# A change to a kernel

A Trainium2 kernel in raw Bass. Each change is traced through the code before it is run; then its result is given, and at the end why.

## The inputs

From the reference program:

~~~python
D_MODEL = 1024
BATCH = 1
SEQ = 512
DEPTH = 1
DEC_BATCH = 1
DEC_SEQ = 32
PAST_LEN = 512
CHUNK = 64
LEFT_CHUNKS = 8
BAND_LEFT = LEFT_CHUNKS * CHUNK
BAND = BAND_LEFT + CHUNK
N_HEADS_A = 8
HEAD_DIM_A = 64
D_ATTN = N_HEADS_A * HEAD_DIM_A
REL_CLIP = 128
N_REL = REL_CLIP + CHUNK
N_HEADS_B = 8
HEAD_DIM_B = 64
D_RWKV = N_HEADS_B * HEAD_DIM_B
DECAY_RANK = 64
ICLR_RANK = 64
GATE_RANK = 128
SHIFT_COLS = 3 * D_RWKV + DECAY_RANK + ICLR_RANK + GATE_RANK
N_BRANCH = 2
PROJ_COLS = 3 * D_ATTN + SHIFT_COLS + N_BRANCH * D_MODEL
D_FF = -(-8 * D_MODEL // (3 * 256)) * 256
RMS_EPS = 1e-6
GN_EPS = 64e-5
NEG_INF = -1e30
kernel_name = 'chunk_hybrid_stream_step'
_drawn_inputs = setup_inputs
def setup_inputs(seed: int = 0) -> dict:
    key = jax.random.key(seed)
    ks = iter(jax.random.split(key, 40))
    nrm = lambda shape, s: jax.random.normal(next(ks), shape, jnp.float32) * s
    W = min(BAND_LEFT, PAST_LEN)
    return {
        'x_prompt': nrm((BATCH, SEQ, D_MODEL), 1.0),
        'x_sample': nrm((DEC_BATCH, DEC_SEQ, D_MODEL), 1.0),
        'cache_attn_k': nrm((DEPTH, DEC_BATCH, W, N_HEADS_A, HEAD_DIM_A), 1.0),
        'cache_attn_v': nrm((DEPTH, DEC_BATCH, W, N_HEADS_A, HEAD_DIM_A), 1.0),
        'state_wkv': nrm((DEPTH, DEC_BATCH, N_HEADS_B, HEAD_DIM_B, HEAD_DIM_B), 0.5),
        'state_shift': nrm((DEPTH, DEC_BATCH, SHIFT_COLS), 1.0),
        'c_prompt': nrm((BATCH, D_MODEL), 1.0),
        'c_sample': nrm((DEC_BATCH, D_MODEL), 1.0),
        'w_ada': nrm((DEPTH, D_MODEL, 6 * D_MODEL), 0.5 * D_MODEL ** -0.5),
        'b_ada': nrm((DEPTH, 6 * D_MODEL), 0.02),
        'g_norm': 1.0 + nrm((DEPTH, 2, D_MODEL), 0.05),
        'w_in': nrm((DEPTH, D_MODEL, PROJ_COLS), D_MODEL ** -0.5),
        'rel_bias': nrm((DEPTH, N_HEADS_A, N_REL), 0.5),
        'mu': jax.random.uniform(next(ks), (DEPTH, SHIFT_COLS), jnp.float32),
        'w0': nrm((DEPTH, D_RWKV), 0.5),
        'w_decay_up': nrm((DEPTH, DECAY_RANK, D_RWKV), 0.5 * DECAY_RANK ** -0.5),
        'a0': nrm((DEPTH, D_RWKV), 0.5),
        'w_iclr_up': nrm((DEPTH, ICLR_RANK, D_RWKV), 0.5 * ICLR_RANK ** -0.5),
        'w_rg_up': nrm((DEPTH, GATE_RANK, D_RWKV), GATE_RANK ** -0.5),
        'k_k': 0.85 + nrm((DEPTH, D_RWKV), 0.1),
        'k_a': 1.0 + nrm((DEPTH, D_RWKV), 0.1),
        'r_k': nrm((DEPTH, N_HEADS_B, HEAD_DIM_B), 0.1),
        'gn_g': 1.0 + nrm((DEPTH, D_RWKV), 0.05),
        'gn_b': nrm((DEPTH, D_RWKV), 0.02),
        'w_out_attn': nrm((DEPTH, D_ATTN, D_MODEL), D_ATTN ** -0.5),
        'w_out_rwkv': nrm((DEPTH, D_RWKV, D_MODEL), D_RWKV ** -0.5),
        'w_out': nrm((DEPTH, D_MODEL, D_MODEL), D_MODEL ** -0.5),
        'w_ffn_in': nrm((DEPTH, D_MODEL, 2 * D_FF), D_MODEL ** -0.5),
        'w_ffn_out': nrm((DEPTH, D_FF, D_MODEL), D_FF ** -0.5),
        'g_final': 1.0 + nrm((D_MODEL,), 0.05),
    }
def setup_inputs(seed=0):
    import zlib
    import numpy as np
    out = dict(_drawn_inputs(seed))
    spreads = {}
    factors = {'cache_attn_k': 5.523,
     'cache_attn_v': 4.749,
     'state_wkv': 2.713,
     'state_shift': 3.541,
     'rel_bias': 5.99,
     'gn_g': 8.0,
     'gn_b': 41.46}
    for name, (base, spread) in spreads.items():
        noise = np.random.default_rng([zlib.crc32(name.encode()), seed]).standard_normal(out[name].shape)
        drawn = base * np.exp(spread * noise) if base else spread * noise
        out[name] = __import__('jax').numpy.asarray(drawn.astype(out[name].dtype))
    for name, factor in factors.items():
        out[name] = (out[name] * factor).astype(out[name].dtype)
    return out
~~~

## The kernel

This version passes the check below. Parts that the changes do not touch are left out, as marked.

~~~python
from contextlib import ExitStack, contextmanager
import concourse.bass as bass
from concourse import mybir
F32 = mybir.dt.float32
F32R = mybir.dt.float32r
ACT = mybir.ActivationFunctionType
ALU = mybir.AluOpType
AX = mybir.AxisListType.X
P = 128
KAPPA = 0.6065306597126334
RMS_EPS, GN_EPS, KK_MIN, NEG = 1e-6, 64e-5, 1e-24, -1e30
class Chain:
# ... lines 13 to 20 left out
        before = self.base + self.n
# ... lines 22 to 26 left out
def build(nc, x_prompt, x_sample, cache_k, cache_v, state_wkv, state_shift, c_prompt, c_sample, w_ada, b_ada,
# ... lines 28 to 33 left out
    L = 64
# ... lines 35 to 39 left out
    NH, DH = 8, 64
# ... lines 41 to 55 left out
    PERS, HH, HL, XT, RAW, HI, LO, ZS, E = 16512, 20224, 37760, 55296, 72832, 89216, 105600, 121984, 152736
    ADDR_EARLY = (HH, HH + 8192, HH + 16384, HH + 24576, ZS, ZS + 8192, ZS + 16384, E + 61440)
    ADDR_LATE = (E + 61440, XT, XT + 8192)
# ... lines 59 to 61 left out
    with ctx:
        def sem(name):
            return ctx.enter_context(nc.semaphore(name))
        at = lambda name, shape, offset, dt=F32: nc.alloc_sbuf_tensor_at(name, shape, dt, offset=offset)
# ... lines 66 to 68 left out
        ident, anti, ones = [at(n, [P, P], PERS + 512 * i) for i, n in enumerate(("ident", "anti", "ones"))]
# ... lines 70 to 80 left out
        xT = at("xT", [P, KD, W], XT)
        x_hi, x_lo = at("x_hi", [P, UC], XT, F32R), at("x_lo", [P, UC], XT + 8192, F32R)
# ... lines 83 to 94 left out
        strictU, inclU, sU32, iU32 = [at(n, [P, L], E + 71488 + 256 * i) for i, n in enumerate(
# ... lines 96 to 105 left out
        ada_w = [at(f"ada_w{k}", [P, UC], a) for k, a in enumerate(ADDR_EARLY)]
        ada_l = [at(f"ada_l{q}", [P, UC], a) for q, a in enumerate(ADDR_LATE)]
# ... lines 108 to 118 left out
        def made(q):
# ... lines 120 to 123 left out
            yield from row((HI, HL)[q], (
                ("ATs", 2, L), ("BDs", 4, L), ("CTs", 2, L), ("XX", 4, L), ("Pb", 2, L), ("KC", 2, P)))
            yield from row((LO, HL + 4608)[q], (("WU", 2, P), ("tk", 3, P)))
        ATs, BDs, CTs, XX, Pb, KC, WU, tk = zip(made(0), made(1))
        X, XT = [x[:, 0:2] for x in XX], [x[:, 2:4] for x in XX]
        SLOT1 = [a + 8192 + 2208 * i for a in (HI, LO, RAW) for i in range(3)]
        sets = [[at(f"{n}{q}", [P, W + (n == "E1")], a) for n, a in zip(("kt", "bh", "kh", "bl", "kl", "rt", "E1"), places)]
                for q, places in enumerate((SLOT1[0:7], [HH + 2208 * i for i in range(7)]))]
# ... lines 132 to 135 left out
        four = [at(n, [P, HP, TS], HL + 13312 + 512 * i) for i, n in enumerate(
# ... lines 137 to 175 left out
        ps = ctx.enter_context(nc.psum_tensor("ps", [P, 8, 512], F32))
# ... lines 177 to 223 left out
        sc_mm, at_ev, tk_ev, masked, cv_mm, cv_ev, x0_done = [sem(n) for n in (
            "sc_mm", "at_ev", "tk_ev", "masked", "cv_mm", "cv_ev", "x0_done")]
# ... lines 226 to 228 left out
        lev_x = [sem(f"lev_x{q}") for q in range(2)]
# ... lines 230 to 258 left out
        U_OB = U_OA + NO
        U_WO = U_OB + NO
        U_UP = U_WO + NWO
        U_DN = U_UP + NUP
        KDN = FT // 2
        U_ST, NST = U_UP + 1, NUP - 1
        NPR, NPL, NSM = 7, 3, 4
        PRODUCT_BANK = (0, 2, 0, 3, 0, 3, 0)
        SUM_BANK = {2: 4, 3: 5, 4: 6, 6: 7}
        PLAIN, SUMMED = (0, 1, 5), (2, 4, 3, 6)
        NLATE = (NSEC - 1) * KD
        NFLIP = NSEC + 1
        def late_upto(u):
            return max(0, min(NLATE, -(-NLATE * (u - 1) // 10)))
        T_QKV = 1
        T_MG = T_QKV + 2 * U_MG
        T_OA = T_MG + 2 * NG
        T_OB = T_OA + KD
        T_WO = T_OB + KD
        T_UP = T_WO + 2 * NWO
        T_DN = T_UP
        T_Y = T_DN + KD
        M_OA = U_OA
        M_OB = M_OA + 3 * NO
        M_WO = M_OB + 3 * NO
        M_UP = M_WO + NWO
        TILES = [(t * P, P) for t in range(TT)] + [(S0, TS)]
        BACK = list(range(2 * KD))
        NT, NR_ = HP * TT, 2 * HP
        part = [slice(0, DH), slice(DH, P)]
        def n_levels(n):
            return 5 if n < NT else 4
        def lev_at(n, lev):
            return 5 * (n // 2) + lev
        def bank(q, i):
# ... lines 294 to 299 stand in the diff
            b = (5, 3, 4, 0)[hp]
            return ps[:, b, 256:256 + DH], ps[:, b, 256 + DH:256 + 2 * DH]
        def operands(n):
            if n == NT:
                return [x[:, :, :].rearrange("p a c -> p (a c)") for x in four]
            hp, t = divmod(n, TT)
            c = slice(t * P, (t + 1) * P)
            q = hp % 2
            return [x[:, c] for x in (kt[q], bh[q], kh[q], rt[q], bl[q], kl[q])] + [zs[:, 2 * HP + hp, 1 + t * P:1 + (t + 1) * P]]
        A_S = (0, 6, 12, 18, 25)
        A_PV = (5, 11, 17, 24, 30)
        def head_at(p, after, late=0):
            for t, s in enumerate(A_S):
                for e in range(2):
                    if p == s + after + e + (late if t == 3 else 0):
                        return t, e
            return None
        def scored(t):
            return TILES[t][1], (t + 1) * P if t < TT else T + TS
        def prelude(eng, link, hp, k):
            q = hp % 2
            z = lambda i: zs[:, hp + i * HP, 1:W + 1]
            p1 = lambda c: par[:, c:c + 1]
            k_hp, a_hp, e1 = kk[:, hp, :], aa[:, hp, :], E1[q]
            tt, sts = eng.tensor_tensor, eng.tensor_scalar
            def at_ends(dst, src):
                ends = e1[:, L:T + 1:L].unsqueeze(2).to_broadcast([P, NCH, L])
                ch = lambda x: x[:, 0:T].rearrange("p (c l) -> p c l", l=L)
                tt(ch(dst), ch(src), ends, ALU.mult)
                return tt(dst[:, S0:W], src[:, S0:W], e1[:, W:W + 1].to_broadcast([P, TS]), ALU.mult)
            if k == 0:
                link(sts(kh[q][:, :], a_hp, p1(KAc + hp), omka[:, hp:hp + 1], ALU.mult, ALU.add))
            if k == 1:
                link(tt(kh[q][:, :], kh[q][:, :], z(1), ALU.mult))
            if k == 2:
# ... lines 335 to 369 left out
        def _(sp):
# ... lines 371 to 373 left out
            def columns(w, col, s):
                sp.dma_start(slot(s, 0, 4), w8(w)[:, 0:4, bass.ds(col, UW)]).then_inc(raw_in[s], 16)
                sp.dma_start(slot(s, 4, 8), w8(w)[:, 4:8, bass.ds(col, UW)]).then_inc(raw_in[s], 16)
# ... lines 377 to 477 left out
            def up(i, s):
                sp.wait_ge(lo_done, i - 1)
                for b in range(2):
                    sp.dma_start(slot(s, 0, 8)[:, :, b * P:b * P + P],
                                 w8(w_ffn_in)[:, :, bass.ds(i * P + (b * FF - U_UP * P), P)]).then_inc(raw_in[s], 16)
            def up_blocks(i, s):
                for m, b in enumerate((1, 0)):
                    sp.dma_start(w_raw[:, s, m * KD * P:(m + 1) * KD * P].rearrange("p (k m) -> p k m", k=KD),
                                 w8(w_ffn_in)[:, :, bass.ds(i * P + (b * FF - U_UP * P), P)]).then_inc(raw_in[s], 16)
# ... lines 487 to 497 left out
            def down_load(m, j):
                s = (U_DN + j) % 2
                for a, b in ((0, KDN // 2), (KDN // 2, KDN)):
                    sp.dma_start(dn(s, a, b), wd[:, j * KDN + a:j * KDN + b, bass.ds(m * P, P)])\
# ... lines 502 to 510 left out
            for t, (_, rows) in enumerate(TILES):
# ... lines 512 to 522 left out
        def _(pool):
# ... lines 524 to 532 left out
            def low(i, s, cols=UC):
# ... lines 534 to 536 left out
                pool.tensor_tensor(w_lo[:, s, 0:cols], w_raw[:, s, 0:cols], w_hi[:, s, 0:cols].bitcast(F32),
                                   ALU.subtract).then_inc(lo_done, 1)
            def low_in_four(i, s):
                pool.wait_ge(hi_done, i + 1)
                pool.wait_ge(unit_mm, i - 1)
                for b in range(0, UC, UC // 4):
                    ins = pool.tensor_tensor(w_lo[:, s, b:b + UC // 4], w_raw[:, s, b:b + UC // 4],
                                             w_hi[:, s, b:b + UC // 4].bitcast(F32), ALU.subtract)
# ... lines 545 to 552 left out
            def keep(m):
                for c in range(2):
                    i = pool.tensor_copy(m[part[c], :], full[part[c], c * L:(c + 1) * L])
# ... lines 556 to 613 left out
            def attn_low(hp):
                pool.wait_ge(oah_done, hp + 1)
                pool.tensor_tensor(oal[:, hp, :], oaT[:, hp, :], oah[:, hp, :].bitcast(F32), ALU.subtract)\
# ... lines 617 to 656 left out
            pool.tensor_tensor(x_lo[:, :], w_raw[:, (U_OB + 1) % 2, :], x_hi[:, :].bitcast(F32), ALU.subtract)\
                .then_inc(lo_done, 1)
            def token_low(c):
                pool.wait_ge(th_done, TH + c + 1)
                for b in range(0, 4, 2):
                    ins = pool.tensor_tensor(tl[:, b:b + 2, c, :], tq[:, c % 2, b:b + 2, :], th[:, b:b + 2, c, :].bitcast(F32),
                                             ALU.subtract)
# ... lines 664 to 669 left out
            def blocks_low(i, s):
                for p in PLAIN:
# ... lines 672 to 674 left out
                    pool.tensor_tensor(slot_of(ws_lo, p), block_source(s, p), slot_of(ws_hi, p).bitcast(F32), ALU.subtract)                        .then_inc(wslo_done, 1)
            two_by_two(pool, U_ST, NST, blocks_low)
            def down_low(i, s):
                pool.wait_ge(hi_done, i + (1 - NST))
                pool.wait_ge(unit_mm, i - (1 + NST))
                pool.tensor_tensor(w_lo[:, 1 - s, 0:KDN * P], w_raw[:, s, 0:KDN * P],
                                   w_hi[:, 1 - s, 0:KDN * P].bitcast(F32), ALU.subtract).then_inc(lo_done, 1)
            two_by_two(pool, U_DN + 2, NDN - 2, down_low)
        @block.scalar
        def _(act):
# ... lines 685 to 698 left out
            for t, (_, rows_) in enumerate(TILES):
# ... lines 700 to 712 left out
            def high(i, s, cols=UC):
# ... lines 714 to 716 left out
                act.activation(w_hi[:, s, 0:cols], w_raw[:, s, 0:cols], ACT.Copy).then_inc(hi_done, 1)
# ... lines 718 to 720 left out
            for k in range(KD):
                act.activation(hh[:, k, 0:H], xn[:, k, 0:H], ACT.Copy, scale=gsc[:, 0, k, 0:1]).then_inc(hh_done, 1)
            high(1, 1)
            act.wait_ge(xd_free, 4)
            for k in range(KD):
                act.activation(hh[:, k, H:S0], xn[:, k, H:S0], ACT.Copy, scale=gsc[:, 0, k, 0:1])
                act.activation(hh[:, k, S0:W], xn[:, k, S0:W], ACT.Copy, scale=gsc[:, 0, k, 1:2]).then_inc(hh_done, 1)
# ... lines 728 to 730 left out
            act.activation(hh[:, :, T:T + 2], mod[:, SH1:SH1 + KD, :], ACT.Copy).then_inc(hh_done, 1)
            act.wait_ge(ext_made, 1)
            act.dma_start(ext_d, rbx[:, 0:EXT]).then_inc(ext_out, 16)
            def projected(n, q, dst, done, count, func=ACT.Identity, scale=1.0):
# ... lines 735 to 738 left out
                act.activation(c, ps[:, b, T - H:T - H + 2], ACT.Copy, scale=scale).then_inc(sh_ev, 1)
# ... lines 740 to 754 left out
            def k_store(t):
# ... lines 756 to 759 left out
                act.activation(ktok[0:rows_, t % 2, :], ps[0:rows_, 4, :], ACT.Copy).then_inc(ktok_ev, 1)
# ... lines 761 to 763 left out
            for i in range(U_MG):
# ... lines 765 to 771 left out
                if i == 1:
                    act.wait_ge(ext_out, 16)
                    act.dma_start(skew_d, bass.AP(tensor=ext_d.tensor, offset=0, ap=[[0, P], [EXT, NH], [1, EXT]]))\
                       .then_inc(skew_out, 16)
                if i == 4:
                    act.wait_ge(skew_out, 16)
                    act.dma_start(bias[:, :, :], bass.AP(tensor=skew_d.tensor, offset=P - 1,
# ... lines 779 to 803 left out
            for g in range(NG):
# ... lines 805 to 819 left out
                    act.wait_ge(kkv, 1)
                    act.activation(ss8[:, :], ss8[:, :], ACT.Sqrt).then_inc(rkk, 1)
                for m in range(2):
                    if g:
                        act.wait_ge(g_out[m], 16 * g + 16)
                    projected(2 * i + m, m, gst[:, m, :], (tile_mm, unit_mm)[m], i + 1, ACT.Sigmoid)
                    if m == 0 and 1 <= g <= HP:
                        act.wait_ge(gate_mm, g)
                        if g >= 2:
                            act.wait_ge(rg_out, RG_OUT + 16 * (g - 1))
                        act.activation(halves(rg_sb[:, :]), pair(3), ACT.Copy).then_inc(rg_ev, 1)
                        act.wait_ge(rg_ev, RG_EV + g)
                        act.dma_start(g_d[2 * KD + g - 1], rg_sb[:, :]).then_inc(rg_out, 16)
                if g == NG - 2:
                    act.wait_ge(lo_done, U_OA - 1)
                    decays(0)
                if g < HP:
                    for j, (dst, b) in enumerate(((cs, W0), (aa, A0))):
                        act.wait_ge(up_mm, 2 * g + j + 1)
                        act.activation(halves(dst[:, g, :]), pair(2 + j), ACT.Sigmoid,
                                       bias=par[:, b + g:b + g + 1]).then_inc(up_ev, 1)
                if g == 4:
                    act.wait_ge(shift_mm, 1)
                    act.activation(shrow[:, :], ps[0:2 * ZT, 6, 0:P], ACT.Copy).then_inc(shift_st, 1)
                    act.wait_ge(shift_st, 1)
                    rowsof = lambda o: o[0, 0].rearrange("(t p) -> t p", p=P)
                    act.dma_start(rowsof(nshift_prompt), shrow[0:ZT, :]).then_inc(shift_out, 16)
                    act.dma_start(rowsof(nshift_sample), shrow[ZT:2 * ZT, :]).then_inc(shift_out, 16)
            act.dma_start(stv[:, :, :], state_wkv[0, 0].rearrange("(a e) v k -> (e v) a k", e=2)).then_inc(st_in, 16)
            def a_turned(n):
                q = n % 2
                act.wait_ge(sc_mm, n + 1)
                act.activation(KC[q][:, :, 0:DH], squares(bank(q, 2), 0, 2), ACT.Copy)
                act.activation(tk[q][:, :, :], bank(q, 2)[:, P:4 * P].rearrange("p (i c) -> p i c", i=3), ACT.Copy)\
                   .then_inc(tk_ev, 1)
# ... lines 855 to 861 stand in the diff
                act.activation(KC[q][:, :, DH:P], squares(bank(q, 2), 0, 2), ACT.Copy).then_inc(cv_ev, 1)
            def a_wu(n):
                q = n % 2
                act.wait_ge(wu_mm, n + 1)
                act.activation(WU[q][:, :, :], bank(q, 2)[:, 0:2 * P].rearrange("p (e c) -> p e c", e=2), ACT.Copy,
                               scale=-1.0).then_inc(wu_ev, 1)
            def a_out(n):
                (hp, t), q = divmod(n, TT), n % 2
                for c, b in enumerate((bank(q, 1), bank(q, 2)[:, 2 * L:])):
                    act.wait_ge((gm_mm, gm_dve)[c], n + 1)
                    c0 = 1 + t * P + c * L
                    act.activation(zs[:, 2 * HP + hp, c0:c0 + L], b[:, 0:L], ACT.Copy)
                    i = act.activation(NN[:, hp, 2 * t + c, :], b[:, L:2 * L], ACT.Copy)
                i.then_inc(gm_act, 1)
            def a_exp(hp, t, e):
                rows_, n = scored(t)
                act.wait_ge(s_biased, 2 * (hp * KS + t) + e + 1)
                v = s_sb[0:rows_, e, 0:n]
                act.activation(v, v, ACT.Exp, bias=rsum[0:rows_, e, 1:2], scale=-1.0, accum_out=rsum[0:rows_, e, 0:1])\
                   .then_inc(p_done, 1)
            def a_turned_p(hp, t, e):
                i = hp * KS + t
                n = (t + 1) * P if t < TT else TT * TS
                act.wait_ge(pt_mm, 2 * i + e + 1)
                if i and e == 0:
                    act.wait_ge(o_mm, i)
                if t == TT:
                    act.activation(pt_sb[0:TS, e, n:n + TS], ps[0:TS, 6 + e, n:n + TS], ACT.Copy)
                act.activation(pt_sb[:, e, 0:n], ps[:, 6 + e, 0:n], ACT.Copy).then_inc(pt_ev, 1)
            def a_values(hp, t):
                c0, rows_ = TILES[t]
                act.wait_ge(o_mm, hp * KS + t + 1)
                act.activation(oaT[:, hp, c0:c0 + rows_], ps[:, 6, 0:rows_], ACT.Copy).then_inc(o_ev, 1)
            def a_attn(u):
                hp, p = divmod(u, 32)
# ... lines 897 to 904 left out
                if p == A_PV[2]:
                    act.wait_ge(kct_mm, hp + 1)
                    act.activation(kcT[:, :], ps[:, 7, :], ACT.Copy).then_inc(kct_ev, 1)
                if p == 31:
                    act.wait_ge(o_ev, hp * KS + KS)
                    act.activation(oah[:, hp, :], oaT[:, hp, :], ACT.Copy).then_inc(oah_done, 1)
# ... lines 911 to 942 left out
            for c, b in enumerate((bank(0, 1), bank(0, 2)[:, 2 * L:])):
                i = act.activation(zs[:, 2 * HP + 2 * c:2 * HP + 2 * c + 2, 1 + S0:1 + W],
                                   b[:, 0:L].rearrange("p (a c) -> p a c", a=2), ACT.Copy)
# ... lines 946 to 957 left out
            act.activation(x_hi[:, :], w_raw[:, s, :], ACT.Copy).then_inc(hi_done, 1)
# ... lines 959 to 963 left out
            for m in range(HP):
                act.wait_ge(ob_f32, m + 1)
                act.activation(obh[:, m, :], sqy[m][:, :], ACT.Copy).then_inc(obh_done, 1)
            for k in range(KD):
                act.wait_ge(mg_f32, k + 1)
                act.activation(mgh[:, k, :], mt1[:, k, :], ACT.Copy).then_inc(mgh_done, 1)
                if k == KD // 2 - 1:
                    high(U_WO, U_WO % 2)
            def tile2(k):
# ... lines 973 to 976 left out
                act.activation(a[:, 0:T], xT[:, k, 0:T], ACT.Copy, scale=gsc[:, 1, k, 0:1])
                act.activation(a[:, S0:W], xT[:, k, S0:W], ACT.Copy, scale=gsc[:, 1, k, 1:2])
                act.activation(a[:, T:T + 2], mod[:, SH2 + k, :], ACT.Copy).then_inc(h_f32, 1)
                act.wait_ge(h_f32, k + 1)
                act.activation(hh[:, k, :], a, ACT.Copy).then_inc(hh_done, 1)
# ... lines 982 to 984 left out
            def token_high(c):
                act.wait_ge(tq_done, TQ + 4 * c + 4)
                act.activation(th[:, :, c, :], tq[:, c % 2, :, :], ACT.Copy).then_inc(th_done, 1)
            def block_high(i, s, p):
# ... lines 989 to 996 left out
                act.activation(slot_of(ws_hi, p), block_source(s, p), ACT.Copy).then_inc(wshi_done, 1)
# ... lines 998 to 1013 left out
            def kept(i, s, which):
# ... lines 1015 to 1018 left out
                act.activation(rest[:, which, :], product_out(s, p), ACT.Copy).then_inc(rest_ev, 1)
# ... lines 1020 to 1040 left out
            def down_high(i, s):
# ... lines 1042 to 1046 left out
                act.activation(w_hi[:, 1 - s, 0:KDN * P], w_raw[:, s, 0:KDN * P], ACT.Copy).then_inc(hi_done, 1)
            def act_high(c):
                act.wait_ge(prod_mm, PROD + LAST + (1 if c < KD else 5 if c < 12 else 3 if c < 14 else 7))
                act.wait_ge(act_f32, c + 1)
                act.activation(act_hi(c), a_f[:, c, :], ACT.Copy).then_inc(ah_done, 1)
# ... lines 1052 to 1068 left out
            for t, (_, rows_) in enumerate(TILES):
# ... lines 1070 to 1077 left out
        def _(dve):
# ... lines 1079 to 1086 left out
            for t, (c0, rows_) in enumerate(TILES):
# ... lines 1088 to 1111 left out
            def norm0():
# ... lines 1113 to 1117 left out
                low_part = lambda k, a, z, c: stt(hl[:, k, a:z], xn[:, k, a:z], gsc[:, 0, k, c:c + 1],
                                                  hh[:, k, a:z].bitcast(F32), ALU.mult, ALU.subtract)
# ... lines 1120 to 1135 left out
                tt(hl[:, :, T:T + 2], mod[:, SH1:SH1 + KD, :], hh[:, :, T:T + 2].bitcast(F32), ALU.subtract)\
# ... lines 1137 to 1162 left out
            for t, (_, rows_) in enumerate(TILES):
# ... lines 1164 to 1177 left out
            def shift(t, q):
                return tt(pz[:, q, :], zs[:, t, 0:W], zs[:, t, 1:W + 1], ALU.subtract)
# ... lines 1180 to 1215 left out
            for k in range(11):
                prelude(dve, link, 0, k)
                if k in (4, 6):
                    kk_scaled(2 + k // 6)
            dve.wait_ge(kk_ready, HP - 1)
            dve.wait_ge(hp_free, 1)
            def v_bonus(hp):
                dve.wait_ge(bon_mm, hp + 1)
                z = lambda i: zs[:, hp + i * HP, 1:W + 1]
                for h in range(2):
                    tt(z(1)[:, h * H:(h + 1) * H], ps[:, 1 + 3 * h, 0:H], z(2)[:, h * H:(h + 1) * H], ALU.mult)
            def v_masks(n):
                q = n % 2
                bc = lambda m, k: m[:, :].unsqueeze(1).to_broadcast([P, k, L])
                strict = strictU if n < NT else sU32
                pairs = lambda x: x.rearrange("p e (i c) -> p e i c", i=2)
                dve.wait_ge(sc_mm, n + 1)
                tt(CTs[q][:, :, :], both_heads(q, 0, 1), bc(strict, 2), ALU.mult).then_inc(ct_done, 1)
                tt(XX[q][:, :, :].rearrange("p (i e) c -> p e i c", i=2), pairs(both_heads(q, 1, 2)),
                   nM0[:, :, :].unsqueeze(1).to_broadcast([P, 2, 2, L]), ALU.mult).then_inc(masked, 1)
                dve.wait_ge(masked, n + 1)
                tt(XX[q][:, :, :], XX[q][:, :, :], bc(dg2, 4), ALU.add).then_inc(x0_done, 1)
            def v_reads(n):
                q = n % 2
                incl = inclU if n < NT else iU32
                pairs = lambda x: x.rearrange("p e (i c) -> p e i c", i=2)
                dve.wait_ge(at_ev, n + 1)
                tt(BDs[q][:, :, :].rearrange("p (i e) c -> p e i c", i=2), pairs(both_heads(q, 3, 2)),
                   incl[:, :].unsqueeze(1).unsqueeze(1).to_broadcast([P, 2, 2, L]), ALU.mult)
            def v_level_p(n, lev):
                q = n % 2
                dve.wait_ge(lev_p_mm[q], lev_at(n, lev) + 1)
                tt(Pb[q][:, :, :], squares(bank(q, 2), 4, 2), lmask[:, lev, :].unsqueeze(1).to_broadcast([P, 2, L]),
                   ALU.mult).then_inc(lev_p[q], 1)
            def v_level_x(n, lev):
# ... lines 1251 to 1263 stand in the diff
                dve.wait_ge(gm_mm, n + 1)
                for c, b in enumerate((bank(q, 0), bank(q, 2))):
                    c0 = t * P + c * L
                    tt(zs[:, hp, 1 + c0:1 + c0 + L], b[:, 0:L], rt[hp % 2][:, c0:c0 + L], ALU.add)
                    i = stt(MT[:, hp, 2 * t + c, :], dg2[:, :], e1[:, c0 + L:c0 + L + 1], b[:, L:2 * L], ALU.mult, ALU.add)
                i.then_inc(gm_dve, 1)
            HUGE = 3.0e38
            def low_of(out, x, y, first, low):
                return dve.tensor_tensor_reduce(out=out, in0=x, in1=y, scale=-1.0, scalar=first, op0=ALU.add, op1=ALU.min,
                                                accum_out=low)
            def v_scores(hp, t, e):
                rows_, n = scored(t)
                i = hp * KS + t
                dve.wait_ge(s_mm, i + 1)
                if i:
                    dve.wait_ge(pt_mm, 2 * i - 1 + e)
                b = lambda m0, m1: bias[0:rows_, hp * 2 + e, m0:m1]
                s = lambda a, z: s_sb[0:rows_, e, a:z]
                low = rsum[0:rows_, e, 1:2]
                if t < TT:
                    low_of(s(0, n), ps[0:rows_, 6 + e, 0:n], b(T - n, T), HUGE, low).then_inc(s_biased, 1)
                else:
                    dve.wait_ge(own_ev, 2 * hp + e + 1)
                    link(low_of(s(0, P), ps[0:rows_, 6 + e, 0:P], b(0, P), rsum[0:rows_, e, 3:4], low))
                    low_of(s(P, T), ps[0:rows_, 6 + e, P:T], b(0, T - P), low, low).then_inc(s_biased, 1)
            def v_own(hp, e):
                dve.wait_ge(own_mm, 2 * hp + e + 1)
                if hp:
                    dve.wait_ge(pt_mm, 2 * hp * KS)
                low_of(s_sb[0:TS, e, T:T + TS], ps[0:TS, 7, e * TS:(e + 1) * TS],
                       bias[0:TS, hp * 2 + e, T - P:T - P + TS], HUGE, rsum[0:TS, e, 3:4]).then_inc(own_ev, 1)
            def v_scale(hp, t, e):
                rows_, n = scored(t)
                i = 2 * (hp * KS + t) + e + 1
                dve.wait_ge(p_done, i)
# ... lines 1299 to 1365 left out
            for c, b in enumerate((bank(0, 0), bank(0, 2))):
# ... lines 1367 to 1409 left out
            for m in range(HP + 1):
# ... lines 1411 to 1416 left out
                if m:
                    dve.wait_ge(obh_done, m)
                    tt(obl[:, m - 1, :], sqy[m - 1][:, :], obh[:, m - 1, :].bitcast(F32), ALU.subtract)\
                        .then_inc(ob_done, 1)
            def merged_low(i):
                dve.wait_ge(mgh_done, i + 1)
                tt(mgl[:, i, :], mt1[:, i, :], mgh[:, i, :].bitcast(F32), ALU.subtract).then_inc(mg_done, 1)
# ... lines 1424 to 1439 left out
            def residual(q, k, gt):
                g = lambda s: mod[:, bass.ds(k + gt, 1), s:s + 1].rearrange("p a b -> p (a b)")
# ... lines 1442 to 1446 left out
            def token_sums(c):
# ... lines 1448 to 1451 left out
                tt(t1, b12, b11, ALU.subtract).then_inc(tq_done, 1)
                tt(t3, b12, b22, ALU.subtract).then_inc(tq_done, 1)
                dve.wait_ge(tq_done, TQ + 4 * c + 1)
                tt(t2, b22, t1, ALU.subtract).then_inc(tq_done, 1)
                dve.wait_ge(tq_done, TQ + 4 * c + 3)
                tt(t4, b21, t2, ALU.subtract).then_inc(tq_done, 1)
            for k in range(KD):
# ... lines 1459 to 1468 left out
                tt(hl[:, k, :], a, hh[:, k, :].bitcast(F32), ALU.subtract).then_inc(h2_done, 1)
# ... lines 1470 to 1474 left out
            def raw_sums(i, s):
# ... lines 1476 to 1479 left out
                tt(block_source(s, 3), a21, a11, ALU.subtract).then_inc(wsum_done, 1)
                tt(block_source(s, 4), a21, a22, ALU.add).then_inc(wsum_done, 1)
            def second_sums(i, s):
# ... lines 1483 to 1488 left out
                tt(block_source(s, 6), raw_block(s, 0, 1), s2, ALU.subtract).then_inc(wsum_done, 1)
            def block_low(i, s, p):
                dve.wait_ge(wshi_done, i * NPR + (WSHI + p + 1 - U_ST * NPR))
                tt(slot_of(ws_lo, p), block_source(s, p), slot_of(ws_hi, p).bitcast(F32), ALU.subtract).then_inc(dlo_done, 1)
# ... lines 1493 to 1496 left out
            def activated(i):
                k = i - U_UP
                a = a_f[:, k, :] if isinstance(k, int) else a_f[:, bass.ds(k, 1), :].rearrange("p a c -> p (a c)")
# ... lines 1500 to 1551 left out
            def act_low(c):
                dve.wait_ge(ah_done, c + 1)
                tt(al[:, c, :], a_f[:, c, :], act_hi(c).bitcast(F32), ALU.subtract).then_inc(act_done, 1)
            def first_down_low(i, s):
                dve.wait_ge(hi_done, i + 1 - NST)
                tt(w_lo[:, 1 - s, 0:KDN * P], w_raw[:, s, 0:KDN * P], w_hi[:, 1 - s, 0:KDN * P].bitcast(F32), ALU.subtract)                    .then_inc(lo_done, 1)
# ... lines 1558 to 1606 left out
        def _(pe):
            def mm(out, lhsT, rhs, start=True, stop=True):
                return pe.matmul(out, lhsT, rhs, start=start, stop=stop)
# ... lines 1610 to 1617 left out
            for t, (_, rows_) in enumerate(TILES):
# ... lines 1619 to 1633 left out
            def rstd_spread():
                pe.wait_ge(diag_done, KS)
                for t, (c0, rows_) in enumerate(TILES):
                    for a, z in ((c0, min(c0 + rows_, H)), (max(c0, H), c0 + rows_)):
                        if a < z:
                            ins = mm(ps[:, 4 + a // H, a % H:a % H + z - a], ones[0:rows_, :], diag[0:rows_, t, a - c0:z - c0])
                ins.then_inc(xd_mm, 1)
            def ada(rows_, sec, k):
                for j in range(4):
                    ins = mm(ps[32 * j:32 * j + 32, ACC[sec], :], sc2[:, k, :], rows_[:, j * 512:(j + 1) * 512],
# ... lines 1644 to 1650 left out
            def early(n):
# ... lines 1652 to 1655 left out
                for j in range(4):
                    c = (j // 2) * D + (j % 2) * 512
                    ins = mm(ps[32 * j:32 * j + 32, ACC[0], :], sc2[:, 2 * a + j // 2, :], ada_w[n][:, c:c + 512],
# ... lines 1659 to 1676 left out
            def product(n, q, s, terms, first=True, last=True, ws=None):
# ... lines 1678 to 1680 left out
                for i, (c, xh, xl) in enumerate(terms):
                    for j, (w, x) in enumerate(((hi, xh), (hi, xl), (lo, xh))):
                        for h in range(2):
                            ins = mm(ps[:, 2 * q + h, 0:H], w[:, c:c + P], x[:, h * H:(h + 1) * H],
                                     first and i == 0 and j == 0, last and i == len(terms) - 1 and j == 2)
                return ins
            def unit(i, s, n0, tiles, between=lambda: None):
                pe.wait_ge(lo_done, i + 1)
                for j, terms in enumerate(tiles):
# ... lines 1690 to 1695 left out
            def column_half(i, m, h, b, js=range(3), k0=0, k1=KD):
                for j in js:
                    w, x = ((w_hi, hh), (w_hi, hl), (w_lo, hh))[j]
                    for k in range(k0, k1):
                        ins = mm(ps[:, b, 0:H], w[:, i, k * UW + m * P:k * UW + (m + 1) * P], x[:, k, h * H:(h + 1) * H],
# ... lines 1701 to 1754 left out
            def rg_product(m):
# ... lines 1756 to 1758 left out
                for h in range(2):
                    ins = mm(ps[:, 6 + h, 0:H], wrg[:, m * P:(m + 1) * P], zs[:, ZT - 1, 1 + h * H:1 + (h + 1) * H])
                ins.then_inc(gate_mm, 1)
            def kk_spread(m0):
                for m in range(m0, m0 + 2):
# ... lines 1764 to 1766 left out
                    for h in range(2):
                        ins = mm(ps[:, b + h, 0:H], indT[32 * h:32 * h + 32, m, :], ss8[32 * h:32 * h + 32, :])
                    ins.then_inc(kkb_mm, 1)
            for g in range(NG):
# ... lines 1771 to 1778 left out
                if g < HP:
# ... lines 1780 to 1782 left out
                    for h in range(2):
                        for j in range(2):
                            rank = slice(j * DH, (j + 1) * DH)
                            ins = mm(ps[:, 4 + 2 * j + h, 0:H], wup[rank, g * P:(g + 1) * P],
                                     zs[rank, ZT - 2, 1 + h * H:1 + (h + 1) * H])
                            if h:
                                ins.then_inc(up_mm, 1)
                if g == 4:
                    pe.wait_ge(up_ev, 2 * HP)
                    pe.wait_ge(rw_consts, 2)
                    pe.wait_ge(zs_ready, 1)
                    pe.wait_ge(rg_ev, RG_EV + HP)
                    pe.transpose(ps[0:2 * ZT, 6, 0:P], shst[:, :, :].rearrange("p s t -> p (s t)"), ident[:, :])\
                      .then_inc(shift_mm, 1)
                if g in (4, 5):
                    for m in range(2 * g - 8, 2 * g - 6):
                        pe.wait_ge(kksq, m + 1)
                        for h in range(2):
                            ins = mm(ps[32 * h:32 * h + 32, 4, 0:H], ind[:, m, :], pz[:, m % 2, h * H:(h + 1) * H],
                                     m == 0, m == HP - 1)
                        ins.then_inc(kk_mm, 1)
                if g == 6:
                    pe.wait_ge(rkk, 1)
                    pe.wait_ge(shift_st, 1)
                    kk_spread(0)
            pe.wait_ge(pair_free, T_OA - 1)
            pe.wait_ge(kk_ready, HP - 1)
            pe.wait_ge(hp_free, 1)
            pe.wait_ge(mod_ready, 1)
            def bonus(hp):
                pe.wait_ge(rk_done, hp + 1)
                for h in range(2):
                    ins = mm(ps[:, 1 + 3 * h, 0:H], bones[:, :], kb[:, h * H:(h + 1) * H])
                ins.then_inc(bon_mm, 1)
            def p_scores(n):
                q = n % 2
                kt_, bh_, kh_, rt_, bl_, kl_, v_ = operands(n)
                if n >= 2:
                    pe.wait_ge(gm_dve, n - 1)
                    pe.wait_ge(gm_act, n - 1)
                if n < NT:
# ... lines 1824 to 1834 stand in the diff
            def p_cv(n):
                q = n % 2
                pe.wait_ge(ct_done, CT + n + 1)
                pe.wait_ge(tk_ev, n + 1)
                for e in range(2):
                    for c in range(2):
                        ins = mm(bank(q, 2)[part[c], e * DH:(e + 1) * DH], CTs[q][part[c], e, :], tk[q][part[c], 2, part[e]])
                ins.then_inc(cv_mm, 1)
            def p_level_p(n, lev):
                q = n % 2
                if lev == 0:
                    pe.wait_ge(x0_done, n + 1)
                    pe.wait_ge(at_ev, n + 1)
                    pe.wait_ge(cv_ev, n + 1)
                else:
# ... lines 1850 to 1867 stand in the diff
                pe.wait_ge(lev_x[q], lev_at(n, n_levels(n)))
                for e in range(2):
                    for c in range(2):
                        ins = mm(bank(q, 2)[part[c], e * P:(e + 1) * P], XT[q][part[c], e, :], KC[q][part[c], e, :])
                ins.then_inc(wu_mm, 1)
            def p_chunks(q, rows_, om, on):
                w_, b_ = WU[q], tk[q]
                each = [(r, e, i) for i, r in enumerate(rows_) for e in range(2)]
                for r, e, i in each:
                    mm(om[i][part[e]], w_[r, e, 0:DH], b_[r, 0, part[e]])
                for r, e, i in each:
                    mm(on[i][part[e]], b_[r, 1, part[e]], b_[r, 2, part[e]], True, False)
                for r, e, i in each:
                    ins = mm(on[i][part[e]], b_[r, 0, part[e]], w_[r, e, DH:P], False, True)
                return ins
            def p_whole(q):
                w_, b_, k_ = WU[q], tk[q], BDs[q]
                each = [(c, e) for c in range(2) for e in range(2)]
                ro, yo = (bank(q, 0), bank(q, 2)), (bank(q, 1), bank(q, 2)[:, 2 * L:])
                for c, e in each:
                    mm(ro[c][part[e], 0:L], w_[part[c], e, 0:DH], k_[part[c], e, :])
                for c, e in each:
                    mm(yo[c][part[e], 0:L], b_[part[c], 2, part[e]], k_[part[c], 2 + e, :], True, False)
                for c, e in each:
                    mm(yo[c][part[e], 0:L], w_[part[c], e, DH:P], k_[part[c], e, :], False, True)
            def p_out(n):
                q = n % 2
                pe.wait_ge(wu_ev, n + 1)
                p_whole(q)
                p_chunks(q, part, (bank(q, 0)[:, L:2 * L], bank(q, 2)[:, L:2 * L]),
                         (bank(q, 1)[:, L:2 * L], bank(q, 2)[:, 3 * L:4 * L])).then_inc(gm_mm, 1)
            def scores(hp, t):
                c0, rows_ = TILES[t]
                i = hp * KS + t
                if i:
# ... lines 1903 to 1907 left out
                for e in range(2):
                    q_ = qk[part[e], hp, c0:c0 + rows_]
                    if t < TT:
                        ins = mm(ps[:, 6 + e, 0:c0 + P], q_, qk[part[e], HP + hp, 0:c0 + P])
                    else:
                        ins = mm(ps[0:rows_, 6 + e, :], q_, kcT[part[e], :])
                ins.then_inc(s_mm, 1)
            def own_scores(hp, e):
                mm(ps[0:TS, 7, e * TS:(e + 1) * TS], qk[part[e], hp, S0:W], qk[part[e], HP + hp, S0:W]).then_inc(own_mm, 1)
# ... lines 1917 to 1925 left out
            def values(hp, t):
                rows_ = TILES[t][1]
                c = [slice(hp * P + e * DH, hp * P + (e + 1) * DH) for e in range(2)]
                o = [ps[part[e], 6, 0:rows_] for e in range(2)]
# ... lines 1930 to 1932 left out
                for b in range(min(t + 1, TT)):
                    for e in range(2):
                        v = vtok[:, b, c[e]] if t < TT else vcs[:, b, part[e]]
                        ins = mm(o[e], v, pt_sb[:, e, b * rows_:(b + 1) * rows_], b == 0, b == t)
                if t == TT:
                    for e in range(2):
                        ins = mm(o[e], vtok[0:TS, TT, c[e]], pt_sb[0:TS, e, TT * TS:(TT + 1) * TS], False, True)
# ... lines 1940 to 1982 left out
            def flip(b, src, done):
                for a in range(HP):
                    for e in range(2):
                        ins = mm(ps[part[e], b, a * DH:(a + 1) * DH], src[part[e], a, :], ident[part[e], part[e]])
# ... lines 1987 to 2000 left out
            def chain(c):
                pe.wait_ge(chain_ev, c)
                for a in range(HP):
                    for e in range(2):
                        ins = mm(ps[part[e], 3 + c % 2, a * DH:(a + 1) * DH],
                                 MT[part[e], a, c, :] if c < NCH else MT4[part[e], a, :],
                                 SS[part[e], c if c < NCH else NCH + 1, a, :])
# ... lines 2008 to 2029 left out
            ins = p_chunks(0, [slice(32 * hp, 32 * hp + 32) for hp in range(HP)], *zip(*[sample_out(hp) for hp in range(HP)]))
# ... lines 2031 to 2041 left out
            for m in range(HP):
# ... lines 2043 to 2046 left out
                for c in range(1, NCH):
                    for e in range(2):
                        mm(ps[part[e], q, c * L:(c + 1) * L], SS[part[e], c, m, :],
                           zs[part[e], m, 1 + c * L:1 + (c + 1) * L])
                for e in range(2):
                    ins = mm(ps[part[e], q + 1, 0:TS], SS[part[e], NCH + 1, m, :], zs[part[e], m, 1 + S0:1 + W])
                ins.then_inc(y_mm, 1)
            for m in range(HP):
# ... lines 2055 to 2059 left out
                for h in range(2):
                    ins = mm(ps[:, b + h, 0:H], bones[:, :], zs[:, 2 * HP + m, 1 + h * H:1 + (h + 1) * H])
# ... lines 2062 to 2064 left out
            for m in range(HP):
                pe.wait_ge(ysq, m + 1)
                for h in range(2):
                    ins = mm(ps[32 * h:32 * h + 32, 4, 0:H], ind[:, m, :], sqy[m][:, h * H:(h + 1) * H],
# ... lines 2069 to 2075 left out
            def spread(m):
                if m >= 2:
                    pe.wait_ge(ob_f32, m - 1)
                for h in range(2):
                    ins = mm(ps[:, 4 * (m % 2) + h, 0:H], indT2[32 * h:32 * h + 32, m, :], ss8b[32 * h:32 * h + 32, :])
# ... lines 2081 to 2094 left out
            def first_out():
                pe.wait_ge(lo_done, U_WO + 1)
                for k in range(KD):
                    pe.wait_ge(mg_done, k + 1)
                    for m in range(2):
                        if k == 0:
                            pe.wait_ge(pair_free, T_WO - 2)
                        for j, (w, x) in enumerate(((w_hi, mgh), (w_hi, mgl), (w_lo, mgh))):
                            for h in range(2):
                                ins = mm(ps[:, 2 * m + h, 0:H], w[:, U_WO % 2, k * UW + m * P:k * UW + (m + 1) * P],
# ... lines 2105 to 2107 left out
            def sum_square(k):
                pe.wait_ge(sq_done, KS + k + 1)
                for h in range(2):
                    ins = mm(ps[:, 4 + h, 0:H], ones[:, :], sq_a[:, k % 2, h * H:(h + 1) * H], k == 0, k == KD - 1)
# ... lines 2112 to 2123 left out
            for k in range(KD):
# ... lines 2125 to 2127 left out
                for t, m in enumerate((1, 0)):
                    c = k * UW + m * P
                    for j, (w, x) in enumerate(((w_hi, hh), (w_hi, hl), (w_lo, hh))):
                        for h in range(2):
                            ins = mm(ps[:, 2 * t + h, 0:H], w[:, U_UP % 2, c:c + P],
# ... lines 2133 to 2135 left out
            def seven(i, s):
# ... lines 2137 to 2140 left out
                for p, x in enumerate((b11, b21, t2, t3, t1, t4, b22)):
# ... lines 2142 to 2151 left out
                    for c in range(HK):
                        w = slice(p * QB + c * P, p * QB + (c + 1) * P)
                        for j, (wt, xt) in enumerate(((ws_hi, xh), (ws_hi, xl), (ws_lo, xh))):
# ... lines 2155 to 2168 left out
            for part_ in range(2):
                pe.wait_ge(lo_done, U_DN - NST + part_ + 1)
                for c, term in enumerate(down_terms(part_)):
# ... lines 2172 to 2190 left out
            for h in range(2):
                for c in range(KDN):
                    hi, lo = act_hi(KDN + c)[:, h * H:(h + 1) * H], al[:, KDN + c, h * H:(h + 1) * H]
                    for j, (w, x) in enumerate(((w_hi, hi), (w_hi, lo), (w_lo, hi))):
                        ins = mm(ps[:, 2 + h, 0:H], w[:, 1, c * P:c * P + P], x, False, c == KDN - 1 and j == 2)
# ... lines 2196 to 2212 left out
def kernel(**inputs):
# ... lines 2214 to 2227 left out
    for i, shape in enumerate(outs):
# ... lines 2229 to 2232 left out
~~~

## The check

Each version is built for the chip and then run in the instruction-level simulator with its race detector on. The run must end, and the outputs must be finite and agree with the reference within bounds. A version can fail by a data race, a semaphore race, a deadlock, NaN or inf, wrong values, a read of memory that it has not written, or a refusal by the build. The simulator fills memory that was never written with NaN and refuses most reads of bytes that still belong to an earlier tile. The race detector takes semaphore waits and drains, with what follows from them, as order. Queue order serves between TensorE's matmuls and transposes, except in the row-tile case below; on another engine it does not order a compute instruction's write after an earlier compute instruction's read, whatever the distance. It also counts as data races, when nothing orders them, two engines on one PSUM bank and 32-partition quadrant, reads included; two matmuls from different row tiles of one tiling mode into one bank and quadrant; and two Pool instructions in which different Q7 cores both read or both write the same 16 partitions, the cores being counted from each operand's start partition. A wait on an engine's compute instruction covers its earlier compute instructions. Most reads of SBUF or PSUM bytes last written under another tensor's name are refused, padding included.

## Change 1, to the kernel above

~~~diff
--- before.py
+++ after.py
@@ -294,6 +294,7 @@
             return ps[:, 3 * q + i, :]
         def squares(b, k, n):
             return b[:, k * L:(k + n) * L].rearrange("p (n c) -> p n c", n=n)
+        SWAPPED, XT_COLS = (1, 5), slice(6 * L, 8 * L)
         def both_heads(q, k, n):
             return ps[:, 3 * q:3 * q + 2, k * L:(k + n) * L]
         def sample_out(hp):
@@ -855,7 +856,7 @@
             def a_at(n):
                 q = n % 2
                 act.wait_ge(masked, n + 1)
-                act.activation(ATs[q][:, :, :], both_heads(q, 2, 1), ACT.Copy).then_inc(at_ev, 1)
+                act.activation(ATs[q][:, :, :], both_heads(q, SWAPPED[1], 1), ACT.Copy).then_inc(at_ev, 1)
             def a_cv(n):
                 q = n % 2
                 act.wait_ge(cv_mm, n + 1)
@@ -1251,13 +1252,13 @@
                 q, s = n % 2, 2 << lev
                 dve.wait_ge(lev_x_mm[q], lev_at(n, lev) + 1)
                 if lev < n_levels(n) - 1:
-                    both = lambda x: bass.AP(tensor=x.tensor, offset=x.offset,
-                                             ap=[list(x.ap[0]), [2 * L + s, 2], [2 * s, L // s], [1, s]])
-                    x = both(XX[q][:, :, :])
-                    tt(x, x, both(bank(q, 0)), ALU.subtract).then_inc(lev_x[q], 1)
+                    both = lambda x, apart: bass.AP(tensor=x.tensor, offset=x.offset,
+                                                    ap=[list(x.ap[0]), [apart + s, 2], [2 * s, L // s], [1, s]])
+                    x = both(XX[q][:, :, :], 2 * L)
+                    tt(x, x, both(bank(q, 0), 2 * 512 + XT_COLS.start), ALU.subtract).then_inc(lev_x[q], 1)
                 else:
                     v = lambda a: a.rearrange("p u (b h s) -> p u b h s", h=2, s=s)[:, :, :, 1, :]
-                    tt(v(XT[q]), v(XT[q]), v(squares(bank(q, 0), 2, 2)), ALU.subtract).then_inc(lev_x[q], 1)
+                    tt(v(XT[q]), v(XT[q]), v(squares(bank(q, 2), 6, 2)), ALU.subtract).then_inc(lev_x[q], 1)
             def v_out(n):
                 (hp, t), q = divmod(n, TT), n % 2
                 e1 = E1[hp % 2]
@@ -1824,11 +1825,11 @@
                     pe.wait_ge(ew_done, n // TT + 1)
                 else:
                     pe.wait_ge(saved, HP)
-                for i, (x, y) in enumerate(((kh_, kt_), (kt_, bh_), (bh_, kt_), (bh_, rt_), (kh_, rt_))):
+                for i, (x, y) in enumerate(((kh_, kt_), (kt_, bh_), (bh_, kt_), (bh_, rt_), (kh_, rt_), (bh_, kt_))):
                     for c in range(2):
                         for e in range(2):
-                            cols = slice(c * L, (c + 1) * L)
-                            mm(bank(q, e)[part[c], i * L:(i + 1) * L], x[part[e], cols], y[part[e], cols])
+                            cols, rows_ = slice(c * L, (c + 1) * L), part[1 - c if i in SWAPPED else c]
+                            mm(bank(q, e)[rows_, i * L:(i + 1) * L], x[part[e], cols], y[part[e], cols])
                 for i, x in enumerate((kt_, bl_, kl_, v_)):
                     ins = pe.transpose(bank(q, 2)[:, i * P:(i + 1) * P], x, ident[:, :])
                 ins.then_inc(sc_mm, 1)
@@ -1850,18 +1851,18 @@
                     pe.wait_ge(lev_x[q], lev_at(n, lev))
                 for e in range(2):
                     for c in range(2):
-                        ins = mm(bank(q, 2)[part[c], (4 + e) * L:(5 + e) * L], ATs[q][part[c], e, :], X[q][part[c], e, :])
+                        ins = mm(bank(q, 2)[part[c], (4 + e) * L:(5 + e) * L], ATs[q][part[1 - c], e, :], X[q][part[1 - c], e, :])
                 ins.then_inc(lev_p_mm[q], 1)
             def p_level_x(n, lev):
                 q = n % 2
                 pe.wait_ge(lev_p[q], lev_at(n, lev) + 1)
-                o = bank(q, 0)
+                o, ot = bank(q, 0), bank(q, 2)[:, XT_COLS]
                 for e in range(2):
                     if lev < n_levels(n) - 1:
                         for c in range(2):
-                            mm(o[part[c], e * L:(e + 1) * L], XT[q][part[c], e, :], Pb[q][part[c], e, :])
+                            mm(o[part[1 - c], e * L:(e + 1) * L], XT[q][part[c], e, :], Pb[q][part[c], e, :])
                     for c in range(2):
-                        ins = mm(o[part[c], (2 + e) * L:(3 + e) * L], Pb[q][part[c], e, :], XT[q][part[c], e, :])
+                        ins = mm(ot[part[c], e * L:(e + 1) * L], Pb[q][part[c], e, :], XT[q][part[c], e, :])
                 ins.then_inc(lev_x_mm[q], 1)
             def p_wu(n):
                 q = n % 2
~~~

### Trace

1. The hunks, in order.
 - Helpers: `SWAPPED = (1, 5)` and `XT_COLS = slice(6 * L, 8 * L)`, which is columns 384:512 with L = 64.
 - `a_at`: ATs now comes from column block 5 of banks 3q and 3q+1; it was block 2.
 - `v_level_x`: the XT half of the update comes from bank(q, 2), columns 384:512; it was bank(q, 0), columns 128:256.
 - `p_scores`: a sixth product (bh_, kt_) is added at columns 320:384. Products 1 and 5 write partition half 1 - c.
 - `p_level_p`: operands are read from half 1 - c, and the output stays in half c.
 - `p_level_x`: X is written to half 1 - c of bank(q, 0), and XT to half c of bank(q, 2).
 No semaphore increment or wait is altered.

2. Does the half layout stay consistent? In `p_scores`, product 1 (kt_, bh_) for c = 0 lands in partitions 64:128, and for c = 1 in 0:64. Product 2 stays at half c. `v_masks` copies blocks 1 and 2 into XX partition by partition, so X holds chunk c in half 1 - c and XT holds it in half c. Product 5 repeats product 2's operands with the halves exchanged, so ATs also holds chunk c in half 1 - c. `p_level_p` multiplies `ATs[q][part[1 - c], e, :]` with `X[q][part[1 - c], e, :]`: both are chunk c, and the result goes to `part[c]`. Pb therefore keeps chunk c in half c, and the values match the old ones.

3. `p_level_x`, level 0: `XT[q][part[c]]` and `Pb[q][part[c]]` both hold chunk c. The X update goes to `o[part[1 - c]]`, where X's chunk c lives. The XT update goes to `ot[part[c]]`, where XT's chunk c lives. The DVE subtraction works on equal partitions, so each update meets its own matrix. Levels 1 to 3 repeat this. At the last level (4 for n < NT, 3 for n = NT) X is skipped and only XT is written. `p_wu` then reads `XT[q][part[c]]` with `KC[q][part[c]]`, both unswapped.

4. Do the masks still fit the swapped X? `nM0`, `dg2` and `lmask` are per-partition constants whose construction is left out. Before the change both halves of X held the same kind of 64 × 64 matrix, for chunk 0 and chunk 1, with the same mask required in each. Exchanging the halves thus needs no different mask. For n = NT, columns 0:64 and 64:128 hold two 32-wide heads each, again alike. `lmask` is applied to Pb, which is not swapped.

5. The hand-built pattern. The tensor `ps` is [P, 8, 512]. bank(q, 0) starts at 3q·512, and bank(q, 2) column 384 is 2·512 + 384 = 1408 elements further. The outer step is `apart + s` = 1408 + s, followed by [2s, L // s] and [1, s].
 - Level 0, s = 2: X takes columns 0,1,4,5,… to 125. XT starts at 1410 and takes the odd blocks, ending at relative 1408 + 127 = 1535, the last column of bank(q, 2).
 - Level 3, s = 16: four blocks of 32 cover 128 columns.
 - On XX, `apart` = 128 reproduces the old pattern.
 For q = 1 the last element is 1536 + 1535 = 3071, inside 4096. There is one PSUM input and one SBUF input, fp32, and no later dimension steps partitions; the Trainium skill (PSUM) allows one tensor input from PSUM. Both product groups have written every element that is read.

6. The last-level read is `squares(bank(q, 2), 6, 2)`, columns 384:512 as [P, 2, 64], the same shape as XT. It equals `XT_COLS`.

7. Does XT's new place overwrite live data? `p_scores` puts the transpose of v_ in bank(q, 2) columns 384:512. `a_turned` copies columns 128:512 to tk and increments `tk_ev`. `p_cv` waits `pe.wait_ge(tk_ev, n + 1)` before level 0. `p_level_p` uses columns 256:384, `p_wu` 0:256, and `p_out` stays below 256. The first XT write comes after `tk_ev`, so v is saved.

8. Does block 5 survive until ATs is copied? Between `p_scores` and `a_at` of one n, bank(q, e) columns 320:384 are written only by product 5. `a_at` waits for `masked`, which follows `sc_mm` through DVE. `p_level_p` at level 0 waits `pe.wait_ge(at_ev, n + 1)`, and no level write touches bank(q, 0) before that. Blocks 3 and 4, read by `v_reads`, keep their columns, and XX still reads blocks 1 and 2.

9. Row tiles into one bank and quadrant inside `p_scores`: products into bank(q, e) all use `x[part[e]]`, so row tile e, for both output halves. Product 5 and the swap change only the column tile. Within bank(q, e) no second row tile appears.

10. Row tiles in the levels. `p_level_p` writes bank(q, 2) half c from row tile 1 - c, while `p_level_x` now writes bank(q, 2) half c from row tile c. That is two row tiles into one bank and quadrant, so queue order would not be enough. Between them stand `v_level_p`, which waits for `lev_p_mm` and increments `lev_p`, and the PE wait `pe.wait_ge(lev_p[q], lev_at(n, lev) + 1)`. In the other direction, `v_level_x` waits `lev_x_mm`, and the next `p_level_p` has `pe.wait_ge(lev_x[q], lev_at(n, lev))`. With n = 0: level_p 0 gives lev_p_mm 1, lev_p 1, level_x 0, lev_x_mm 1, lev_x 1, level_p 1. At n = 2 the base is `5 * (n // 2)` = 5 and the chain is alike. Every pair is ordered by semaphores.

11. Entering and leaving. `p_cv` writes bank(q, 2) half c from row tile c. `p_level_p` at level 0 uses tile 1 - c but waits for `cv_ev`, which ACT raises after reading the result of `cv_mm`. The last `p_level_x` and `p_wu` are separated by `lev_x`. Bank(q, 0) half 1 - c from tile c follows `p_scores` from tile 0 through the DVE `lev_p` chain. `p_out` waits for `wu_ev`, behind `wu_mm` and `lev_x`. Within one `p_level_x`, bank(q, 0) half 0 is fed only by tile 1 and half 1 only by tile 0, while bank(q, 2) takes tile c in half c. Had XT stayed in bank(q, 0), the tiles would have met; it has moved.

12. Engine collisions on bank(q, 2): DVE now reads it in `v_level_x`. PE's next write there waits for `lev_x`. ACT's reads are `a_turned` and `a_cv`, both finished before level 0 (`tk_ev`, `cv_ev`), and `a_wu`, after `wu_mm`. `a_out` of n - 2 is closed by `gm_act` in `p_scores`. If a checker took the AP's whole span, bank(q, 1) would be included. `a_at` is finished by `at_ev`, and `p_out` writes bank(q, 1) only after `wu_ev`. The other q uses the other three banks.

13. Accumulation bits: all the moved matmuls are single start/stop groups. `p_whole` and `p_chunks` open accumulation groups with no level matmul of the same q between. Operand and output starts are at partitions 0 or 64, legal tile positions by the Trainium skill (TensorE); `p_scores` already pairs row tile e with column tile c, 64 × 64 in fp32.

14. Weighing. The swap is followed through every printed producer and consumer, and the 1408 offset is exact. The riskiest new access is the XT matmul into bank(q, 2), from a different row tile than `p_level_p`; `pe.wait_ge(lev_p[q], lev_at(n, lev) + 1)` and the `lev_x` wait close it. The remaining risk is a left-out reader of X or a block. The forecast is a pass.

Verdict before the run: it passes the check (chance of passing: 90 in 100).

### Result

The version passed the check. It also gave the right result on a Trainium2 chip.

## Why change 1 passed

A near version failed with a data race:

~~~text
PsumBankConflict: PSUM bank conflict (core 0): PE WRITE(ps) and the earlier PE WRITE(ps) both use PSUM bank 0, partitions 0-31, and nothing orders them: the earlier instruction is PE instruction #2371 and engine PE is only synchronized with PE instructions through #2364. PSUM collision: two Tensor Engine matmuls from different row tiles (stationary operands at SBUF partitions 64 and 0, tiling mode 64x64) write the same PSUM bank quadrant (partitions 0-63 and 0-63) without ordering. The PE array runs different row tiles of one tiling mode concurrently; on trn2 this is NRT error 1004 (PSUM_COLLISION) at 4 or more fp32 columns per matmul and silently wrong sums at 1-2 columns.
[cut]
~~~

From that version to this one:

~~~diff
--- before.py
+++ after.py
@@ -295,5 +295,5 @@
         def squares(b, k, n):
             return b[:, k * L:(k + n) * L].rearrange("p (n c) -> p n c", n=n)
-        SWAPPED = (1, 5)
+        SWAPPED, XT_COLS = (1, 5), slice(6 * L, 8 * L)
         def both_heads(q, k, n):
             return ps[:, 3 * q:3 * q + 2, k * L:(k + n) * L]
@@ -1253,11 +1253,11 @@
                 dve.wait_ge(lev_x_mm[q], lev_at(n, lev) + 1)
                 if lev < n_levels(n) - 1:
-                    both = lambda x: bass.AP(tensor=x.tensor, offset=x.offset,
-                                             ap=[list(x.ap[0]), [2 * L + s, 2], [2 * s, L // s], [1, s]])
-                    x = both(XX[q][:, :, :])
-                    tt(x, x, both(bank(q, 0)), ALU.subtract).then_inc(lev_x[q], 1)
+                    both = lambda x, apart: bass.AP(tensor=x.tensor, offset=x.offset,
+                                                    ap=[list(x.ap[0]), [apart + s, 2], [2 * s, L // s], [1, s]])
+                    x = both(XX[q][:, :, :], 2 * L)
+                    tt(x, x, both(bank(q, 0), 2 * 512 + XT_COLS.start), ALU.subtract).then_inc(lev_x[q], 1)
                 else:
                     v = lambda a: a.rearrange("p u (b h s) -> p u b h s", h=2, s=s)[:, :, :, 1, :]
-                    tt(v(XT[q]), v(XT[q]), v(squares(bank(q, 0), 2, 2)), ALU.subtract).then_inc(lev_x[q], 1)
+                    tt(v(XT[q]), v(XT[q]), v(squares(bank(q, 2), 6, 2)), ALU.subtract).then_inc(lev_x[q], 1)
             def v_out(n):
                 (hp, t), q = divmod(n, TT), n % 2
@@ -1857,5 +1857,5 @@
                 q = n % 2
                 pe.wait_ge(lev_p[q], lev_at(n, lev) + 1)
-                o = bank(q, 0)
+                o, ot = bank(q, 0), bank(q, 2)[:, XT_COLS]
                 for e in range(2):
                     if lev < n_levels(n) - 1:
@@ -1863,5 +1863,5 @@
                             mm(o[part[1 - c], e * L:(e + 1) * L], XT[q][part[c], e, :], Pb[q][part[c], e, :])
                     for c in range(2):
-                        ins = mm(o[part[c], (2 + e) * L:(3 + e) * L], Pb[q][part[c], e, :], XT[q][part[c], e, :])
+                        ins = mm(ot[part[c], e * L:(e + 1) * L], Pb[q][part[c], e, :], XT[q][part[c], e, :])
                 ins.then_inc(lev_x_mm[q], 1)
             def p_wu(n):
~~~

The easiest break was two row tiles meeting in one bank and quadrant. After the swap, `mm(o[part[1 - c], e * L:(e + 1) * L], XT[q][part[c], e, :], Pb[q][part[c], e, :])` writes bank(q, 0), half 1 - c, from row tile c. The near version wrote its XT product into half c of that same bank, with no wait between. Likely the reported pair is the X matmul with c = 1 (stationary at partition 64) and the following XT matmul with c = 0 (stationary at 0). Both would write bank 0, partitions 0-63, which fits the message.

Here XT goes to `ot[part[c], e * L:(e + 1) * L]` with `ot = bank(q, 2)[:, XT_COLS]`, so within one `p_level_x` each bank half sees one row tile.

Bank(q, 2) also receives `p_level_p` in half c from tile 1 - c. `pe.wait_ge(lev_p[q], lev_at(n, lev) + 1)` orders it before XT, and `pe.wait_ge(lev_x[q], lev_at(n, lev))` orders XT before the next level. The old v in columns 384:512 is already copied, since `p_cv` waits for `tk_ev`. The DVE pattern reaches the new columns by 2·512 + 384 = 1408 elements.

The deciding rule, that different row tiles of one tiling mode may not write one bank and quadrant unordered, stands in the message and in the Trainium skill (PSUM).

The trace in hindsight. The forecast was right. Steps 10 and 11 decided it: they followed row tiles through banks (q, 0) and (q, 2), and step 11 named the near version's fault ("Had XT stayed in bank(q, 0), the tiles would have met"). Recounted, 1408, 1410, 1535 and 3071 hold. Step 4 rested on left-out mask construction, and step 14 left open an unseen reader of X or a block. The correct outputs in the simulator and on the chip settle both doubts for the tested inputs.

To carry over. When a change swaps output partition halves of small TensorE matmuls, list for each PSUM bank and quadrant the row tile of every writer, and require a covering semaphore wait or an explicit drain wherever two row tiles of one tiling mode meet.
